# A change to a kernel

A Trainium2 kernel in Tile. Each change is traced through the code before it is run; then its result is given, and at the end why.

## The inputs

From the reference program:

~~~python
D_MODEL = 1024
BATCH = 1
SEQ = 1024
DEPTH = 1
RET_HEADS = D_MODEL // 256
RET_QK_DIM = D_MODEL
RET_V_DIM = 2 * D_MODEL
RET_HEAD_QK = RET_QK_DIM // RET_HEADS
RET_HEAD_V = RET_V_DIM // RET_HEADS
RET_CHUNK = 128
ROPE_BASE = 10000.0
GN_EPS = 1e-5
CONV_DIM = D_MODEL
CONV_WIDTH = 31
LN_EPS = 1e-5
RMS_EPS = 1e-6
IN_SPLITS = (RET_QK_DIM, RET_QK_DIM, RET_V_DIM, RET_V_DIM, CONV_DIM, CONV_DIM, CONV_DIM, D_MODEL, D_MODEL)
IN_WIDTH = sum(IN_SPLITS)
kernel_name = "hybrid_retention_conformer_gated_block"
_drawn_inputs = setup_inputs
def setup_inputs(seed: int = 0) -> dict:
    key = jax.random.key(seed)
    ks = jax.random.split(key, 16)
    f32 = jnp.float32
    x = jax.random.normal(ks[0], (BATCH, SEQ, D_MODEL), f32)
    c = jax.random.normal(ks[1], (BATCH, D_MODEL), f32)
    offsets = jax.random.randint(ks[2], (BATCH, 1), 0, 4096, dtype=jnp.int32)
    positions = offsets + jnp.arange(SEQ, dtype=jnp.int32)[None, :]
    w_ada = jax.random.normal(ks[3], (DEPTH, D_MODEL, 3 * D_MODEL), f32) * (0.1 * D_MODEL ** -0.5)
    b_ada = jax.random.normal(ks[4], (DEPTH, 3 * D_MODEL), f32) * 0.02
    pre_norm_g = 1.0 + 0.05 * jax.random.normal(ks[5], (DEPTH, D_MODEL), f32)
    w_in = jax.random.normal(ks[6], (DEPTH, D_MODEL, IN_WIDTH), f32) * D_MODEL ** -0.5
    conv_w = jax.random.normal(ks[7], (DEPTH, CONV_WIDTH, CONV_DIM), f32) * CONV_WIDTH ** -0.5
    conv_b = jax.random.normal(ks[8], (DEPTH, CONV_DIM), f32) * 0.02
    conv_ln_g = 1.0 + 0.05 * jax.random.normal(ks[9], (DEPTH, CONV_DIM), f32)
    conv_ln_b = jax.random.normal(ks[10], (DEPTH, CONV_DIM), f32) * 0.02
    w_ret_out = jax.random.normal(ks[11], (DEPTH, RET_V_DIM, D_MODEL), f32) * RET_V_DIM ** -0.5
    w_conv_out = jax.random.normal(ks[12], (DEPTH, CONV_DIM, D_MODEL), f32) * CONV_DIM ** -0.5
    w_out = jax.random.normal(ks[13], (DEPTH, D_MODEL, D_MODEL), f32) * D_MODEL ** -0.5
    post_norm_g = 1.0 + 0.05 * jax.random.normal(ks[14], (DEPTH, D_MODEL), f32)
    return {"x": x, "c": c, "positions": positions, "w_ada": w_ada, "b_ada": b_ada,
            "pre_norm_g": pre_norm_g, "w_in": w_in, "conv_w": conv_w, "conv_b": conv_b,
            "conv_ln_g": conv_ln_g, "conv_ln_b": conv_ln_b, "w_ret_out": w_ret_out,
            "w_conv_out": w_conv_out, "w_out": w_out, "post_norm_g": post_norm_g}
def setup_inputs(seed=0):
    import zlib
    import numpy as np
    out = dict(_drawn_inputs(seed))
    spreads = {}
    factors = {'pre_norm_g': 5.113,
     'conv_b': 8.0,
     'conv_ln_g': 8.0,
     'conv_ln_b': 36.022,
     'post_norm_g': 8.0}
    for name, (base, spread) in spreads.items():
        noise = np.random.default_rng([zlib.crc32(name.encode()), seed]).standard_normal(out[name].shape)
        drawn = base * np.exp(spread * noise) if base else spread * noise
        out[name] = __import__('jax').numpy.asarray(drawn.astype(out[name].dtype))
    for name, factor in factors.items():
        out[name] = (out[name] * factor).astype(out[name].dtype)
    return out
~~~

## The kernel

This version passes the check below. Parts that the changes do not touch are left out, as marked.

~~~python
from contextlib import ExitStack
import numpy as np
import concourse.bass as bass
import concourse.tile as tile
from concourse import mybir
from concourse._compat import with_exitstack
F32 = mybir.dt.float32
F32R = mybir.dt.float32r
I32 = mybir.dt.int32
AF = mybir.ActivationFunctionType
ALU = mybir.AluOpType
PSUM = bass.MemoryType.PSUM
DRAM = bass.MemoryType.DRAM
P = 128
S = 1024
D = 1024
KK = 8
H = 4
C = 256
NCH = S // C
CW = 31
LATER = 300
PAIRS = ((2, 4, 6), (0, 2))
WIDE = ((0,), (1,), (2, 3))
MAGIC = 12582912.0
TWO_PI = 6.283185307179586
Q0, K0, V0, ZR0, UV0, UG0, ZC0, GA0, GB0 = 0, 1024, 2048, 4096, 6144, 7168, 8192, 9216, 10240
GAMMA = [1.0 - 2.0 ** (-5 - h) for h in range(H)]
ROW_SHIFT, ROW_SCALE, ROW_PRE, ROW_CB, ROW_LNG, ROW_LNB, ROW_CW = 0, 1, 2, 3, 4, 5, 6
NROWS = 6 + CW
NIN = 11 * D
NCONST = 40
def shape_constants():
# ... lines 34 to 43 left out
    t[:, 34] = np.pi / 2
    return t.astype(np.float32)
def inv_two_pi_parts():
    v, parts = 1.0 / TWO_PI, []
    import math
    for _ in range(4):
        m, e = math.frexp(v)
        q = math.ldexp(float(round(m * 2 ** 12)), e - 12)
        parts.append(q)
        v -= q
    return parts
@with_exitstack
def block_kernel(ctx: ExitStack, tc: tile.TileContext, x, c, positions, w_ada, w_in, w_ret_out, w_conv_out,
                 w_out, chan, last, consts, out):
    nc = tc.nc
    V, A, G, T = nc.vector, nc.scalar, nc.gpsimd, nc.tensor
    x2, out2 = x[0], out[0]
    w_ada = w_ada[0].rearrange("(p k) n -> p k n", k=KK)
    w_ret, w_conv, w_o = w_ret_out, w_conv_out, w_out
    const = ctx.enter_context(tc.tile_pool(name="const", bufs=1))
    unit = ctx.enter_context(tc.tile_pool(name="unit", bufs=41))
    wst = ctx.enter_context(tc.tile_pool(name="wst", bufs=2))
    whl = ctx.enter_context(tc.tile_pool(name="whl", bufs=3))
    tmp = ctx.enter_context(tc.tile_pool(name="tmp", bufs=7))
    small = ctx.enter_context(tc.tile_pool(name="small", bufs=2))
    psum = ctx.enter_context(tc.tile_pool(name="psum", bufs=8, space=PSUM))
    dram = ctx.enter_context(tc.tile_pool(name="dram", bufs=1, space=DRAM))
    def U(dt=F32, shape=(P, 1024), name="u"):
        return unit.tile(list(shape), dt, name=name, tag="u")
    def TMP(dt=F32, shape=(P, 512), name="t"):
        return tmp.tile(list(shape), dt, name=name, tag="t")
    def PS(name="ps"):
        return psum.tile([P, 512], F32, name=name, tag="ps")
    def LD(name="ld"):
        return wst.tile([P, 1024], F32, name=name, tag="ld", bufs=2)
    def f(ap):
        return ap.bitcast(F32)
    cvec = const.tile([P, KK], F32, name="cvec")
    nc.sync.dma_start(out=cvec, in_=c)
    cst = const.tile([P, NCONST], F32, name="cst")
    nc.scalar.dma_start(out=cst, in_=consts)
    vec = const.tile([P, 8, NROWS], F32, name="vec")
    nc.scalar.dma_start(out=vec, in_=chan)
    ident = const.tile([P, P], F32, name="ident")
    G.memset(ident, 0.0)
    G.affine_select(out=ident, in_=ident, compare_op=ALU.not_equal, fill=1.0, base=0,
                    pattern=[[-1, P]], channel_multiplier=1)
    cmask = const.tile([P, P], F32, name="cmask")
# ... lines 92 to 94 left out
    onesr = const.tile([P, P], F32R, name="onesr")
    V.memset(f(onesr), 1.0)
    ones = f(onesr)
    nhalf = cst[:, 33:34]
    def split(src, hi, lo, lo_eng):
        A.copy(out=hi, in_=src)
        lo_eng.tensor_tensor(out=lo, in0=src, in1=f(hi), op=ALU.subtract)
    wcount = [0]
    def load_w(w, half, ci):
        st = wst.tile([P, 4, 256], F32, name="ws", tag="ws")
        nc.sync.dma_start(out=st, in_=w[ci, half])
        hi = whl.tile([P, 4, 256], F32R, name="wh", tag="wh")
        lo = whl.tile([P, 4, 256], F32R, name="wl", tag="wl")
        wcount[0] += 1
        split(st, hi, lo, G if wcount[0] <= 4 else V)
        return hi, lo
    def load_chunk(w, c0, half=0):
        return [load_w(w, half + i, c0 // 256) for i in range(2)]
    def mm3(ps, pairs, start, stop):
        n = len(pairs)
        for i, (a, b) in enumerate(pairs):
            T.matmul(ps, a[0], b[0], start=start and i == 0, stop=False)
            T.matmul(ps, a[0], b[1], start=False, stop=False)
            T.matmul(ps, a[1], b[0], start=False, stop=stop and i == n - 1)
    def proj_T(ch, src, cb, th, name):
        ps = PS(name)
        pairs = []
        for k in range(4 * len(ch)):
            hi, lo = ch[k // 4]
            cs = slice(cb * P, cb * P + P)
            ts = slice(th * 512, th * 512 + 512)
            pairs.append(((hi[:, k % 4, cs], lo[:, k % 4, cs]), (src[k][0][:, ts], src[k][1][:, ts])))
        mm3(ps, pairs, True, True)
        return ps
    def load_wide(w, c0, qk):
        hi, lo = load_w(w, qk % 2, c0 // 256 + qk // 2)
        return [t.rearrange("p (k x) n -> p k (x n)", x=2) for t in (hi, lo)]
    def wide_proj(w, c0, src, name, done, each):
        pss = [PS(name) for _ in range(8)]
        for pq in WIDE:
            ch = {qk: load_wide(w, c0, qk) for qk in pq}
            for tt in range(8):
                ts = slice(tt * P, tt * P + P)
                pairs = []
                for qk in pq:
                    for k in range(2):
                        s_ = src[2 * qk + k]
                        pairs.append(((s_[0][:, ts], s_[1][:, ts]), (ch[qk][0][:, k, :], ch[qk][1][:, k, :])))
                mm3(pss[tt], pairs, pq[0] == 0, pq[-1] == 3)
                if pq[-1] == 3:
                    done(tt, pss[tt])
                else:
                    each(tt)
    def proj_group(ch, src, tiles, name):
        pss = [PS(name) for _ in tiles]
        for k in range(KK):
            hi, lo = ch[k // 4]
            for ps, (cb, th) in zip(pss, tiles):
                cs = slice(cb * P, cb * P + P)
                ts = slice(th * 512, th * 512 + 512)
                mm3(ps, [((hi[:, k % 4, cs], lo[:, k % 4, cs]), (src[k][0][:, ts], src[k][1][:, ts]))],
                    k == 0, k == KK - 1)
        return pss
    bgq, bgp = [], []
    credit = {id(bgq): 0.0, id(bgp): 0.0}
    def pump(dve, pool=1.0):
        for q_, b_ in ((bgq, dve), (bgp, pool)):
            left = credit[id(q_)] + b_
            while q_ and left > 0:
                cost, fn = q_.pop(0)
                fn()
                left -= cost
            credit[id(q_)] = min(left, 0.0)
    def load_x(t):
        xx = U(name="x")
        nc.sync.dma_start(out=xx, in_=x2[t * P:(t + 1) * P, :])
        return xx
    def load_ada(s_, k):
        a_ = U(name="ada")
        nc.sync.dma_start(out=a_, in_=w_ada[:, k, s_ * 1024:(s_ + 1) * 1024])
        return a_
    adat = [load_ada(1, k) for k in range(8)] + [load_ada(0, k) for k in range(6)]
    xt = [load_x(t) for t in range(3)]
    adat += [load_ada(0, k) for k in range(6, 8)]
    xt.append(load_x(3))
    wg0 = load_chunk(w_in, UG0)
    xt += [load_x(t) for t in range(4, 8)]
    cbs = [TMP(F32, (P, 4, P), "cbs") for _ in range(2)]
    for k in range(KK):
        G.tensor_scalar(out=cbs[k // 4][:, k % 4, :], in0=ones, scalar1=cvec[:, k:k + 1], scalar2=1.0,
                        op0=ALU.mult, op1=ALU.mult)
    mps = [PS("mod") for _ in range(4)]
    mod = const.tile([P, 2, 8], F32, name="mod")
    Av = const.tile([P, 8], F32, name="Av")
    Bv = const.tile([P, 8], F32, name="Bv")
    for s_ in range(2):
# ... lines 191 to 214 left out
    ss = const.tile([P, KK], F32, name="ss")
    rs = const.tile([P, KK], F32, name="rs")
    hT = [(U(F32R, name="hh"), U(F32R, name="hl")) for k in range(KK)]
    def make_h(th):
        for t in range(th * 4, th * 4 + 4):
            junk = LD("junk")
            A.activation(out=junk, in_=xt[t], func=AF.Square, accum_out=ss[:, t:t + 1])
            V.tensor_scalar(out=rs[:, t:t + 1], in0=ss[:, t:t + 1], scalar1=1.0 / D, scalar2=1e-6,
                            op0=ALU.mult, op1=ALU.add)
            G.tensor_tensor(out=rs[:, t:t + 1], in0=rs[:, t:t + 1], in1=nhalf, op=ALU.pow)
            V.tensor_scalar(out=xt[t], in0=xt[t], scalar1=rs[:, t:t + 1], scalar2=None, op0=ALU.mult)
        for k in range(KK):
            sl = slice(th * 512, (th + 1) * 512)
            tp = PS("xtp")
            for j in range(4):
                T.transpose(tp[:, j * P:(j + 1) * P], xt[th * 4 + j][:, k * P:(k + 1) * P], ident)
            hi, lo = hT[k]
            h32 = TMP(name="h32")
            A.activation(out=hi[:, sl], in_=tp, func=AF.Identity, scale=Av[:, k:k + 1], bias=Bv[:, k:k + 1])
            if k % 2:
                A.activation(out=h32, in_=tp, func=AF.Identity, scale=Av[:, k:k + 1], bias=Bv[:, k:k + 1])
            else:
                V.tensor_scalar(out=h32, in0=tp, scalar1=Av[:, k:k + 1], scalar2=Bv[:, k:k + 1],
                                op0=ALU.mult, op1=ALU.add)
            V.tensor_tensor(out=lo[:, sl], in0=h32, in1=f(hi[:, sl]), op=ALU.subtract)
    cout_d = [dram.tile([P, 1024], F32, name=f"cout_d{i}") for i in range(8)]
    csum_d = dram.tile([P, 1024], F32, name="csum_d")
    mb_d = [dram.tile([P, 1024], F32, name=f"mb_d{i}") for i in range(8)]
    r_d = [dram.tile([P, 1024], F32, name=f"r_d{i}") for i in range(16)]
    csum = U(name="csum")
    ln_tasks = []
    def conv_tasks(i, a):
        st = {}
        def begin():
            st["o"] = U(name="co")
            V.tensor_scalar(out=st["o"], in0=a, scalar1=vec[:, i, ROW_CW + 30:ROW_CW + 31],
                            scalar2=vec[:, i, ROW_CB:ROW_CB + 1], op0=ALU.mult, op1=ALU.add)
        def tap(s_):
            k = 30 - s_
            with tc.high_priority(offset=-LATER):
                V.scalar_tensor_tensor(out=st["o"][:, s_:], in0=a[:, 0:1024 - s_],
                                       scalar=vec[:, i, ROW_CW + k:ROW_CW + k + 1], in1=st["o"][:, s_:],
                                       op0=ALU.mult, op1=ALU.add)
        def end():
            nc.sync.dma_start(out=cout_d[i], in_=st["o"])
            if i == 0:
                V.tensor_copy(out=csum, in_=st["o"])
            else:
                V.tensor_tensor(out=csum, in0=csum, in1=st["o"], op=ALU.add)
        bgq.append((1.0, begin))
        for s_ in range(1, CW):
            bgq.append((1.7, lambda s_=s_: tap(s_)))
        bgq.append((0.0, end))
        if i == 7:
            bgq.append((0.0, lambda: nc.sync.dma_start(out=csum_d, in_=csum)))
    gp_d = dram.tile([P, 1024], F32, name="gp_d")
    gst = {}
    def gate_task(k):
        if k == 0:
            gst["acc"] = U(name="gacc")
        a_ = LD("gada")
        nc.sync.dma_start(out=a_, in_=w_ada[:, k, 2048:3072])
        if k:
            V.scalar_tensor_tensor(out=gst["acc"], in0=a_, scalar=cvec[:, k:k + 1], in1=gst["acc"],
                                   op0=ALU.mult, op1=ALU.add)
        else:
            V.tensor_scalar(out=gst["acc"], in0=a_, scalar1=cvec[:, k:k + 1], scalar2=None, op0=ALU.mult)
    def gate_end():
        gacc = gst["acc"]
        lst = LD("lst")
        nc.sync.dma_start(out=lst[0:1, :], in_=last[0:1, :])
        V.tensor_tensor(out=gacc[0:1, :], in0=gacc[0:1, :], in1=lst[0:1, :], op=ALU.add)
        nc.sync.dma_start(out=gp_d, in_=gacc)
    def gate_rows():
        gacc, gpost = U(name="gacc2"), U(name="gpost")
        nc.sync.dma_start(out=gacc, in_=gp_d)
        nc.sync.dma_start(out=gpost, in_=last[1].partition_broadcast(P))
        for n in range(2):
            ps = PS("gate")
            sl = slice(n * 512, (n + 1) * 512)
            T.matmul(ps, ones, gacc[:, sl], start=True, stop=True)
            V.tensor_tensor(out=gpost[:, sl], in0=ps, in1=gpost[:, sl], op=ALU.mult)
        return gpost
    tr = {}
    def trig_begin():
        posi = U(I32, name="posi")
        nc.sync.dma_start(out=posi, in_=positions.partition_broadcast(P))
        ang = tr["a2"] = U(name="ang")
        V.tensor_copy(out=ang, in_=posi)
        V.tensor_scalar(out=ang, in0=ang, scalar1=cst[:, 32:33], scalar2=None, op0=ALU.mult)
        a1 = U(F32R, name="a1")
        A.copy(out=a1, in_=ang)
        tr["a1"] = f(a1)
        V.tensor_tensor(out=ang, in0=ang, in1=f(a1), op=ALU.subtract)
    cp = inv_two_pi_parts()
    def turns(src, n, red, first):
        src, cc = tr[src], cp[n]
        if first:
            tr["acc"], tr["t1"], tr["t2"] = U(name="tacc"), U(name="tr1"), U(name="tr2")
        acc, t1, t2 = tr["acc"], tr["t1"], tr["t2"]
# ... lines 315 to 321 left out
        V.tensor_scalar(out=t1, in0=src, scalar1=cc, scalar2=MAGIC, op0=ALU.mult, op1=ALU.add)
        V.tensor_scalar(out=t1, in0=t1, scalar1=-MAGIC, scalar2=None, op0=ALU.add)
        V.scalar_tensor_tensor(out=p_, in0=src, scalar=cc, in1=t1, op0=ALU.mult, op1=ALU.subtract)
        if not first:
            V.tensor_tensor(out=acc, in0=acc, in1=t2, op=ALU.add)
    def trig_end():
        acc, t1 = tr["acc"], tr["t1"]
        V.tensor_scalar(out=t1, in0=acc, scalar1=1.0, scalar2=MAGIC, op0=ALU.mult, op1=ALU.add)
        V.tensor_scalar(out=t1, in0=t1, scalar1=-MAGIC, scalar2=None, op0=ALU.add)
        V.tensor_tensor(out=acc, in0=acc, in1=t1, op=ALU.subtract)
        V.tensor_scalar(out=acc, in0=acc, scalar1=0.49999997, scalar2=-0.49999997, op0=ALU.min, op1=ALU.max)
        V.scalar_tensor_tensor(out=t1, in0=acc, scalar=-1.0, in1=acc, op0=ALU.mult, op1=ALU.max)
        tr["sin"], tr["cos"] = U(name="sinT"), U(name="cosT")
        A.activation(out=tr["sin"], in_=acc, func=AF.Sin, scale=6.2831850)
        A.activation(out=tr["cos"], in_=t1, func=AF.Sin, scale=-6.2831850, bias=cst[:, 34:35])
    bgp.append((4.0, trig_begin))
    for j, (src, n, red) in enumerate((("a1", 0, 1), ("a1", 1, 1), ("a2", 0, 1), ("a1", 2, 0), ("a2", 1, 0),
                                       ("a1", 3, 0), ("a2", 2, 0))):
        bgp.append((3.5 if red else 1.2, lambda src=src, n=n, red=red, j=j: turns(src, n, red, j == 0)))
    bgp.append((5.0, trig_end))
    def u_chunk(ci):
        wg = load_chunk(w_in, UG0 + 256 * ci) if ci else wg0
        sg = {}
        for th in range(2):
            if ci == 0:
                make_h(th)
            pss = proj_group(wg, hT, [(0, th), (1, th)], "pg") if ci == 0 else None
            for cb in range(2):
                ps = pss[cb] if ci == 0 else proj_T(wg, hT, cb, th, "pg")
                sg[cb, th] = TMP(name="sg")
                A.activation(out=sg[cb, th], in_=ps, func=AF.Sigmoid)
                if ci or (cb and th):
                    pump(4.0, 4.0)
        wv = load_chunk(w_in, UV0 + 256 * ci)
        for cb in range(2):
            a = U(name="a")
            for th in range(2):
                ps = proj_T(wv, hT, cb, th, "pu")
                V.tensor_tensor(out=a[:, th * 512:(th + 1) * 512], in0=ps, in1=sg[cb, th], op=ALU.mult)
                pump(3.2, 4.0)
            conv_tasks(2 * ci + cb, a)
    for ci in range(3):
        u_chunk(ci)
    while "cos" not in tr:
        pump(0.0, 5.0)
    sinT, cosT = tr["sin"], tr["cos"]
    def rot_proj(h, c0):
        ch = load_chunk(w_in, c0 + 256 * h)
        res, kf = [], []
        for th in range(2):
            sl = slice(th * 512, (th + 1) * 512)
            p1 = proj_T(ch, hT, 0, th, "pq1")
            p2 = proj_T(ch, hT, 1, th, "pq2")
            t_a, t_b, t_c, t_d = TMP(name="ta"), TMP(name="tb"), TMP(name="tcc"), TMP(name="td")
            if c0 == K0:
                kf.append(U(F32, (P, 2, 512), "kf"))
                f_a, f_c = kf[th][:, 0, :], kf[th][:, 1, :]
            else:
                f_a, f_c = t_a, t_c
            V.tensor_tensor(out=t_a, in0=p1, in1=cosT[:, sl], op=ALU.mult)
            V.tensor_tensor(out=t_c, in0=p1, in1=sinT[:, sl], op=ALU.mult)
            V.tensor_tensor(out=t_b, in0=p2, in1=sinT[:, sl], op=ALU.mult)
            V.tensor_tensor(out=t_d, in0=p2, in1=cosT[:, sl], op=ALU.mult)
            V.tensor_tensor(out=f_a, in0=t_a, in1=t_b, op=ALU.subtract)
            V.tensor_tensor(out=f_c, in0=t_c, in1=t_d, op=ALU.add)
            hi = U(F32R, (P, 2, 512), "qkh")
            lo = U(F32R, (P, 2, 512), "qkl")
            split(f_a, hi[:, 0, :], lo[:, 0, :], V)
            split(f_c, hi[:, 1, :], lo[:, 1, :], V)
            res.append((hi, lo))
            pump(4.5, 3.0)
        return (res, kf) if kf else res
    qk0 = (rot_proj(0, Q0), rot_proj(0, K0))
    u_chunk(3)
    def z_proj(h, o_tiles):
        for cz in range(2):
            ch = load_chunk(w_in, ZR0 + 512 * h + 256 * cz)
            for cb in range(2):
                eb = 2 * cz + cb
                for th in range(2):
                    ps = proj_T(ch, hT, cb, th, "pz")
                    sz = TMP(name="sz")
                    A.activation(out=sz, in_=ps, func=AF.Silu)
                    tp = PS("otp")
                    for j in range(4):
                        tt = th * 4 + j
                        T.transpose(tp[:, j * P:(j + 1) * P], o_tiles[tt // 2][:, tt % 2, eb * P:(eb + 1) * P], ident)
                    r = TMP(name="r")
                    V.tensor_tensor(out=r, in0=sz, in1=tp, op=ALU.mult)
                    nc.sync.dma_start(out=r_d[h * 4 + eb][:, th * 512:(th + 1) * 512], in_=r)
                    pump(3.3, 2.5)
    o_prev = None
    for h in range(H):
        q, kT = (rot_proj(h, Q0), rot_proj(h, K0)) if h else qk0
        if o_prev is not None:
            z_proj(h - 1, o_prev)
        kT, kf = kT
        kna = (U(F32R, (P, 4, 256), "knh"), U(F32R, (P, 4, 256), "knl"))
        knb = U(F32R, (P, 4, 256), "knx")
        kn = [(kna[0][:, t, :], kna[1][:, t, :]) if t < 4 else (knb[:, t - 4, :], knb[:, t - 2, :]) for t in range(6)]
        for tp_ in range(3):
            ps = PS("kn")
            for b in range(2):
                jt = tp_ * 2 + b
                for hf in range(2):
                    T.transpose(ps[:, b * 256 + hf * P:b * 256 + hf * P + P],
                                kf[jt // 4][:, hf, (jt % 4) * P:(jt % 4 + 1) * P], ident)
            if tp_ < 2:
                dh, dl = kna[0][:, 2 * tp_:2 * tp_ + 2, :], kna[1][:, 2 * tp_:2 * tp_ + 2, :]
            else:
                dh, dl = knb[:, 0:2, :], knb[:, 2:4, :]
            split(ps.rearrange("p (b n) -> p b n", n=256), dh, dl, V)
        sca = [U(F32R, name="sca") for _ in range(2)]
        scb = U(F32R, (P, 4, 256), "scb")
# ... lines 436 to 461 left out
        o_tiles, Sn = [], {}
# ... lines 463 to 483 left out
        vl = [U(F32R, (P, 2, 512), "vl") for _ in range(4)]
        def evac_v(tt, ps):
            tp_, b = tt // 2, tt % 2
            g_ = cst[:, h * 2 + b:h * 2 + b + 1]
            A.activation(out=vh[tp_][:, b, :], in_=ps, func=AF.Copy, scale=g_)
            V.scalar_tensor_tensor(out=vl[tp_][:, b, :], in0=ps, scalar=g_, in1=f(vh[tp_][:, b, :]),
                                   op0=ALU.mult, op1=ALU.subtract)
            if b:
                pump(3.3, 2.5)
                if tp_ in (2, 3):
                    state(tp_ - 2)
        wide_proj(w_in, V0 + 512 * h, hT, "pv", evac_v, lambda tt: pump(1.6, 1.2))
        for n in range(NCH):
# ... lines 497 to 499 left out
            for ib in range(2):
# ... lines 501 to 503 left out
                for jb in range(ib + 1):
                    vh_, vl_ = sc_t[n][jb]
                    isl = slice((ib - jb) * P, (ib - jb + 1) * P)
                    pairs.append(((vh_[:, isl], vl_[:, isl]), (vh[n][:, jb, :], vl[n][:, jb, :])))
                if n:
                    Sh, Sl = Sn[n]
                    isl = slice((tt % 4) * P, (tt % 4 + 1) * P)
                    for hf in range(2):
                        pairs.append(((q[n // 2][0][:, hf, isl], q[n // 2][1][:, hf, isl]),
                                      (Sh[:, hf, :], Sl[:, hf, :])))
                mm3(ps, pairs, True, True)
                st6 = small.tile([P, 6], F32, name="st6", tag="st6")
                mv = small.tile([P, 2], F32, name="mv", tag="mv")
                V.bn_stats(out=st6, in_=ps)
                V.bn_aggr(out=mv, in_=st6)
                rr = small.tile([P, 2], F32, name="rr", tag="rr")
                ec = 16 + h * 2 + ib
                V.tensor_scalar(out=rr[:, 0:1], in0=mv[:, 1:2], scalar1=cst[:, ec:ec + 1], scalar2=None, op0=ALU.add)
                G.tensor_tensor(out=rr[:, 0:1], in0=rr[:, 0:1], in1=nhalf, op=ALU.pow)
                V.tensor_scalar(out=rr[:, 1:2], in0=mv[:, 0:1], scalar1=rr[:, 0:1], scalar2=-1.0,
                                op0=ALU.mult, op1=ALU.mult)
                A.activation(out=o_tiles[tt // 2][:, tt % 2, :], in_=ps, func=AF.Identity,
                             scale=rr[:, 0:1], bias=rr[:, 1:2])
                pump(1.0, 0.5)
        o_prev = o_tiles
    pump(1e9, 1e9)
    pump(1e9, 1e9)
    mean = U(name="mean")
    sqs = U(name="sqs")
    rstd = U(name="rstd")
    csum2 = U(name="csum2")
    def ln_stats():
        nc.sync.dma_start(out=csum2, in_=csum_d)
        for th in range(2):
            ps = PS("mean")
            T.matmul(ps, ones, csum2[:, th * 512:(th + 1) * 512], start=True, stop=True)
            A.activation(out=mean[:, th * 512:(th + 1) * 512], in_=ps, func=AF.Copy, scale=1.0 / D)
    def ln_sq(i):
        d = LD("cld")
        nc.sync.dma_start(out=d, in_=cout_d[i])
        V.tensor_tensor(out=d, in0=d, in1=mean, op=ALU.subtract)
        if i == 0:
            A.activation(out=sqs, in_=d, func=AF.Square)
        else:
            A.activation(out=d, in_=d, func=AF.Square)
            V.tensor_tensor(out=sqs, in0=sqs, in1=d, op=ALU.add)
    v8 = const.tile([P, 8], F32, name="v8")
    def ln_rstd():
        for th in range(2):
# ... lines 553 to 559 left out
        V.tensor_scalar(out=v8, in0=v8, scalar1=1.0 / D, scalar2=1e-5, op0=ALU.mult, op1=ALU.add)
        G.tensor_tensor(out=v8, in0=v8, in1=nhalf.to_broadcast([P, 8]), op=ALU.pow)
        for th in range(2):
            dg = TMP(F32, (P, 4, P), "dg")
            dd = U(F32R, (P, 2, 4, P), "dd")
            V.tensor_tensor(out=dg, in0=ident.unsqueeze(1).to_broadcast([P, 4, P]),
                            in1=v8[:, th * 4:th * 4 + 4].unsqueeze(2).to_broadcast([P, 4, P]), op=ALU.mult)
            split(dg, dd[:, 0], dd[:, 1], V)
            rdiag.append(dd)
    rdiag = []
    def ln_spread():
        for th in range(2):
            ps = PS("rstd")
            for j in range(2):
                T.matmul(ps, onesr, rdiag[th][:, j].rearrange("p b n -> p (b n)"), start=(j == 0), stop=(j == 1))
            A.copy(out=rstd[:, th * 512:(th + 1) * 512], in_=ps)
    ln_tasks.append((1.0, ln_stats))
    for i in range(8):
        ln_tasks.append((2.4, lambda i=i: ln_sq(i)))
    ln_tasks.append((20.0, ln_rstd))
    bgp.extend(ln_tasks)
    for k in range(KK):
        bgp.append((1.3, lambda k=k: gate_task(k)))
    bgp.append((1.2, gate_end))
    z_proj(H - 1, o_prev)
    pump(1e9, 1e9)
    bT = []
    for ci in range(4):
        ch = load_chunk(w_in, ZC0 + 256 * ci)
        for cb in range(2):
            i = 2 * ci + cb
            szs = []
            for th in range(2):
                ps = proj_T(ch, hT, cb, th, "pzc")
                szs.append(TMP(name="szc"))
                A.activation(out=szs[th], in_=ps, func=AF.Silu)
            if i == 0:
                ln_spread()
            b0 = LD("b0")
            nc.sync.dma_start(out=b0, in_=cout_d[i])
            V.tensor_tensor(out=b0, in0=b0, in1=mean, op=ALU.subtract)
            V.tensor_tensor(out=b0, in0=b0, in1=rstd, op=ALU.mult)
            A.activation(out=b0, in_=b0, func=AF.Silu, scale=vec[:, i, ROW_LNG:ROW_LNG + 1],
                         bias=vec[:, i, ROW_LNB:ROW_LNB + 1])
            hi, lo = U(F32R, name="bh"), U(F32R, name="bl")
            for th in range(2):
                sl = slice(th * 512, (th + 1) * 512)
                sz = szs[th]
                V.tensor_tensor(out=sz, in0=sz, in1=b0[:, sl], op=ALU.mult)
                split(sz, hi[:, sl], lo[:, sl], V)
            bT.append((hi, lo))
    for ci in range(4):
        ch = load_chunk(w_in, GB0 + 256 * ci)
        sgb = {}
        for cb in range(2):
            for th in range(2):
                ps = proj_T(ch, hT, cb, th, "pgb")
                sgb[cb, th] = TMP(name="sgb")
                A.activation(out=sgb[cb, th], in_=ps, func=AF.Sigmoid)
        ch = load_chunk(w_conv, 256 * ci)
        for cb in range(2):
            for th in range(2):
                ps = proj_T(ch, bT, cb, th, "pyb")
                m = sgb[cb, th]
                V.tensor_tensor(out=m, in0=ps, in1=m, op=ALU.mult)
                nc.sync.dma_start(out=mb_d[2 * ci + cb][:, th * 512:(th + 1) * 512], in_=m)
    sga = []
    for ci in range(4):
        ch = load_chunk(w_in, GA0 + 256 * ci)
        if ci == 2:
            gpost = gate_rows()
        for cb in range(2):
            g_ = U(name="sga")
            for th in range(2):
                ps = proj_T(ch, hT, cb, th, "pga")
                A.activation(out=g_[:, th * 512:(th + 1) * 512], in_=ps, func=AF.Sigmoid)
            sga.append(g_)
    mT, acc_m = [], []
    def load_r(e):
        st = LD("rld")
        nc.sync.dma_start(out=st, in_=r_d[e])
        hi, lo = U(F32R, name="rh"), U(F32R, name="rl")
        split(st, hi, lo, V)
        return hi, lo
    for eh in range(2):
        rT = [load_r(eh * 8 + e) for e in range(3)]
        ch0 = load_chunk(w_ret, 0, half=2 * eh)
        rT += [load_r(eh * 8 + e) for e in range(3, 8)]
        for ci in range(4):
            ch = load_chunk(w_ret, 256 * ci, half=2 * eh) if ci else ch0
            order = [(0, 0), (0, 1), (1, 0), (1, 1)]
            pss = proj_group(ch, rT, order, "pya") if ci == 0 else None
            for cb, th in order:
                i = 2 * ci + cb
                sl = slice(th * 512, (th + 1) * 512)
                ps = pss.pop(0) if ci == 0 else proj_T(ch, rT, cb, th, "pya")
                y = TMP(name="ya")
                V.tensor_tensor(out=y, in0=ps, in1=sga[i][:, sl], op=ALU.mult)
                if eh == 0:
                    if th == 0:
                        acc_m.append(U(name="accm"))
                        mld = LD("mld")
                        nc.sync.dma_start(out=mld, in_=mb_d[i])
                    V.tensor_tensor(out=acc_m[i][:, sl], in0=mld[:, sl], in1=y, op=ALU.add)
                else:
                    if th == 0:
                        mT.append((U(F32R, name="mh"), U(F32R, name="ml")))
                    V.tensor_tensor(out=y, in0=acc_m[i][:, sl], in1=y, op=ALU.add)
                    split(y, mT[i][0][:, sl], mT[i][1][:, sl], V)
    xr = []
    for t in range(8):
        xr.append(U(name="xr"))
        nc.sync.dma_start(out=xr[t], in_=x2[t * P:(t + 1) * P, :])
    ys = [U(name="y") for _ in range(8)]
    ssp = const.tile([P, 8], F32, name="ssp")
    ssy = const.tile([P, 8, 3], F32, name="ssy")
    def square(t, ps, w, j):
        jk = TMP(name="jk")
        A.activation(out=jk[:, 0:w], in_=ps[:, 0:w], func=AF.Square, accum_out=ssy[:, t, j:j + 1])
    def evac_o(t, ps):
        square(t, ps, 512, 0)
        V.tensor_tensor(out=ys[t][:, 0:512], in0=ps, in1=gpost[:, 0:512], op=ALU.mult)
    wide_proj(w_o, 0, mT, "py", evac_o, lambda t: None)
    for ci in range(2, 4):
        ch = load_chunk(w_o, 256 * ci)
        for t in range(8):
            ps = PS("py")
            pairs = []
            ts = slice(t * P, t * P + P)
# ... lines 689 to 696 left out
            else:
                sst = small.tile([P, 1], F32, name="sst", tag="sst")
# ... lines 699 to 709 left out
def tiles_of(w):
    k, n = w.shape
    return np.ascontiguousarray(w.reshape(k // 512, 4, P, n // 256, 256).transpose(3, 0, 2, 1, 4))
def wide_tiles_of(w):
    k, n = w.shape
    return np.ascontiguousarray(w.reshape(k // 256, 2, P, n // 512, 512).transpose(3, 0, 2, 1, 4)).reshape(
        n // 256, 2, P, 4, 256)
def w_in_tiles(w):
    return np.concatenate([tiles_of(w[:, :V0]), wide_tiles_of(w[:, V0:ZR0]), tiles_of(w[:, ZR0:])])
def w_out_tiles(w):
    return np.concatenate([wide_tiles_of(w[:, :512]), tiles_of(w[:, 512:])])
def kernel(**inputs):
# ... lines 722 to 731 left out
        "w_in": w_in_tiles(i["w_in"][0]),
# ... lines 733 to 741 left out
    for name, a in arrays.items():
        a = np.ascontiguousarray(a)
        feeds[f"in_{name}"] = a
        args.append(nc.dram_tensor(f"in_{name}", a.shape, mybir.dt.from_np(a.dtype), kind="ExternalInput").ap())
    args.append(nc.dram_tensor("out_0", (1, S, D), F32, kind="ExternalOutput").ap())
# ... lines 747 to 751 left out
~~~

## The check

Each version is built for the chip and then run in the instruction-level simulator with its race detector on. The run must end, and the outputs must be finite and agree with the reference within bounds. A version can fail by a data race, a semaphore race, a deadlock, NaN or inf, wrong values, a read of memory that it has not written, or a refusal by the build. The simulator fills memory that was never written with NaN and refuses most reads of bytes that still belong to an earlier tile. Tile gives a tile its slot at its first write; tiles of one tag take their slots in the order in which the code first writes them, while other ready work may be reordered; a deadlock over slots is found when the kernel is built. The race detector takes semaphore waits and drains, with what follows from them, as order. Queue order serves between TensorE's matmuls and transposes, except in the row-tile case below; on another engine it does not order a compute instruction's write after an earlier compute instruction's read, whatever the distance. It also counts as data races, when nothing orders them, two engines on one PSUM bank and 32-partition quadrant, reads included; two matmuls from different row tiles of one tiling mode into one bank and quadrant; and two Pool instructions in which different Q7 cores both read or both write the same 16 partitions, the cores being counted from each operand's start partition. A wait on an engine's compute instruction covers its earlier compute instructions. Most reads of SBUF or PSUM bytes last written under another tensor's name are refused, padding included.

## Change 1, to the kernel above

~~~diff
--- before.py
+++ after.py
@@ -20,6 +20,7 @@
 NCH = S // C
 CW = 31
 LATER = 300
+PLAIN = 1
 PAIRS = ((2, 4, 6), (0, 2))
 WIDE = ((0,), (1,), (2, 3))
 MAGIC = 12582912.0
@@ -61,10 +62,10 @@
     w_ada = w_ada[0].rearrange("(p k) n -> p k n", k=KK)
     w_ret, w_conv, w_o = w_ret_out, w_conv_out, w_out
     const = ctx.enter_context(tc.tile_pool(name="const", bufs=1))
-    unit = ctx.enter_context(tc.tile_pool(name="unit", bufs=41))
+    unit = ctx.enter_context(tc.tile_pool(name="unit", bufs=37))
     wst = ctx.enter_context(tc.tile_pool(name="wst", bufs=2))
     whl = ctx.enter_context(tc.tile_pool(name="whl", bufs=3))
-    tmp = ctx.enter_context(tc.tile_pool(name="tmp", bufs=7))
+    tmp = ctx.enter_context(tc.tile_pool(name="tmp", bufs=8))
     small = ctx.enter_context(tc.tile_pool(name="small", bufs=2))
     psum = ctx.enter_context(tc.tile_pool(name="psum", bufs=8, space=PSUM))
     dram = ctx.enter_context(tc.tile_pool(name="dram", bufs=1, space=DRAM))
@@ -155,6 +156,64 @@
                 mm3(ps, [((hi[:, k % 4, cs], lo[:, k % 4, cs]), (src[k][0][:, ts], src[k][1][:, ts]))],
                     k == 0, k == KK - 1)
         return pss
+    def load_s(w, ci):
+        st = []
+        for half in range(2):
+            st.append(wst.tile([P, 4, 256], F32, name="ws", tag="ws"))
+            nc.sync.dma_start(out=st[half], in_=w[ci, half])
+        n0, n1 = slice(0, P), slice(P, 256)
+        a11, a21, a12, a22 = st[0][:, :, n0], st[0][:, :, n1], st[1][:, :, n0], st[1][:, :, n1]
+        wa = wst.tile([P, 2, 4, P], F32R, name="wa", tag="wa", bufs=1)
+        split(a11, wa[:, 0], wa[:, 1], V)
+        x1 = wst.tile([P, 4, 256], F32, name="x1", tag="xs", bufs=1)
+        V.tensor_tensor(out=x1[:, :, n0], in0=a21, in1=a22, op=ALU.add)
+        V.tensor_tensor(out=x1[:, :, n1], in0=x1[:, :, n0], in1=a11, op=ALU.subtract)
+        x2 = wst.tile([P, 4, 256], F32, name="x2", tag="xs2", bufs=1)
+        V.tensor_tensor(out=x2[:, :, n0], in0=a12, in1=x1[:, :, n1], op=ALU.subtract)
+        V.tensor_tensor(out=x2[:, :, n1], in0=a11, in1=a21, op=ALU.subtract)
+        res = []
+        for x in (x1, x2, st[1]):
+            hi = whl.tile([P, 4, 256], F32R, name="wh", tag="wh")
+            lo = whl.tile([P, 4, 256], F32R, name="wl", tag="wl")
+            split(x, hi, lo, V)
+            res.append((hi, lo))
+        sets = {"11": (wa[:, 0], wa[:, 1])}
+        for names, (hi, lo) in zip((("S1", "S2"), ("S4", "S3"), ("12", "22")), res):
+            for j, name in enumerate(names):
+                sets[name] = (hi[:, :, j * P:(j + 1) * P], lo[:, :, j * P:(j + 1) * P])
+        return sets
+    def strassen(wset, bset, name, evac, each):
+        def prod(ps, a, b, start):
+            hi, lo = wset[a]
+            for k in range(4):
+                bh, bl = bset[b][k]
+                for i, (l_, r_) in enumerate(((hi, bh), (hi, bl), (lo, bh))):
+                    T.matmul(ps, l_[:, k, :], r_, start=start and k == 0 and i == 0, stop=k == 3 and i == 2,
+                             skip_group_check=True)
+            each()
+        def kept(ps, what):
+            t = TMP(name=what)
+            A.copy(out=t, in_=ps)
+            return t
+        pa, pc, pb = PS(name + "a"), PS(name + "c"), PS(name + "b")
+        prod(pa, "11", "11", True)
+        p1 = kept(pa, "p1")
+        prod(pc, "S1", "T1", True)
+        p5 = kept(pc, "p5")
+        prod(pa, "S2", "T2", False)
+        u2 = kept(pa, "u2")
+        prod(pc, "S4", "22", False)
+        V.tensor_tensor(out=u2, in0=pc, in1=u2, op=ALU.add)
+        evac(0, 1, u2, u2)
+        prod(pa, "S3", "T3", False)
+        u3 = kept(pa, "u3")
+        V.tensor_tensor(out=u3, in0=u3, in1=p5, op=ALU.add)
+        evac(1, 1, u3, u3)
+        prod(pb, "12", "21", True)
+        V.tensor_tensor(out=p1, in0=pb, in1=p1, op=ALU.add)
+        evac(0, 0, p1, p1)
+        prod(pa, "22", "T4", False)
+        evac(1, 0, pa, p5)
     bgq, bgp = [], []
     credit = {id(bgq): 0.0, id(bgp): 0.0}
     def pump(dve, pool=1.0):
@@ -393,28 +452,9 @@
         return (res, kf) if kf else res
     qk0 = (rot_proj(0, Q0), rot_proj(0, K0))
     u_chunk(3)
-    def z_proj(h, o_tiles):
-        for cz in range(2):
-            ch = load_chunk(w_in, ZR0 + 512 * h + 256 * cz)
-            for cb in range(2):
-                eb = 2 * cz + cb
-                for th in range(2):
-                    ps = proj_T(ch, hT, cb, th, "pz")
-                    sz = TMP(name="sz")
-                    A.activation(out=sz, in_=ps, func=AF.Silu)
-                    tp = PS("otp")
-                    for j in range(4):
-                        tt = th * 4 + j
-                        T.transpose(tp[:, j * P:(j + 1) * P], o_tiles[tt // 2][:, tt % 2, eb * P:(eb + 1) * P], ident)
-                    r = TMP(name="r")
-                    V.tensor_tensor(out=r, in0=sz, in1=tp, op=ALU.mult)
-                    nc.sync.dma_start(out=r_d[h * 4 + eb][:, th * 512:(th + 1) * 512], in_=r)
-                    pump(3.3, 2.5)
-    o_prev = None
+    o_d = [dram.tile([P, 8, 512], F32, name=f"o_d{i}") for i in range(H)]
     for h in range(H):
         q, kT = (rot_proj(h, Q0), rot_proj(h, K0)) if h else qk0
-        if o_prev is not None:
-            z_proj(h - 1, o_prev)
         kT, kf = kT
         kna = (U(F32R, (P, 4, 256), "knh"), U(F32R, (P, 4, 256), "knl"))
         knb = U(F32R, (P, 4, 256), "knx")
@@ -525,7 +565,61 @@
                 A.activation(out=o_tiles[tt // 2][:, tt % 2, :], in_=ps, func=AF.Identity,
                              scale=rr[:, 0:1], bias=rr[:, 1:2])
                 pump(1.0, 0.5)
-        o_prev = o_tiles
+            nc.sync.dma_start(out=o_d[h][:, 2 * n:2 * n + 2, :], in_=o_tiles[n])
+    hT2 = {"11": [(hT[k][0][:, 0:512], hT[k][1][:, 0:512]) for k in range(4)],
+           "21": [(hT[k + 4][0][:, 0:512], hT[k + 4][1][:, 0:512]) for k in range(4)],
+           "22": [(hT[k + 4][0][:, 512:], hT[k + 4][1][:, 512:]) for k in range(4)],
+           "T1": [(hT[k][0][:, 512:], hT[k][1][:, 512:]) for k in range(4)],
+           "T2": [], "T3": [], "T4": []}
+    t1s = [U(F32, (P, 2, 512), "t1s") for _ in range(2)]
+    lh, rh_ = slice(0, 512), slice(512, 1024)
+    def sums_of(k):
+        x0, x1 = LD("x0"), LD("x1")
+        V.tensor_tensor(out=x0, in0=f(hT[k][0]), in1=f(hT[k][1]), op=ALU.add)
+        V.tensor_tensor(out=x1, in0=f(hT[k + 4][0]), in1=f(hT[k + 4][1]), op=ALU.add)
+        t1 = t1s[k // 2][:, k % 2, :]
+        V.tensor_tensor(out=t1, in0=x0[:, rh_], in1=x0[:, lh], op=ALU.subtract)
+        V.tensor_tensor(out=x0[:, lh], in0=x1[:, rh_], in1=x0[:, rh_], op=ALU.subtract)
+        V.tensor_tensor(out=x0[:, rh_], in0=x1[:, rh_], in1=t1, op=ALU.subtract)
+        V.tensor_tensor(out=x1[:, lh], in0=x1[:, lh], in1=x0[:, rh_], op=ALU.subtract)
+        for name, src in (("T3", x0[:, lh]), ("T2", x0[:, rh_]), ("T4", x1[:, lh])):
+            t = U(F32R, (P, 2, 512), name)
+            split(src, t[:, 0, :], t[:, 1, :], V)
+            hT2[name].append((t[:, 0, :], t[:, 1, :]))
+    for k in range(4):
+        sums_of(k)
+    sga_d = [dram.tile([P, 1024], F32, name=f"sga_d{i}") for i in range(8)]
+    sgb_d = [dram.tile([P, 1024], F32, name=f"sgb_d{i}") for i in range(8)]
+    b_d = [dram.tile([P, 1024], F32, name=f"b_d{i}") for i in range(8)]
+    def evac_g(dst):
+        def evac(i, th, src, t):
+            A.activation(out=t, in_=src, func=AF.Sigmoid)
+            nc.sync.dma_start(out=dst[i][:, th * 512:(th + 1) * 512], in_=t)
+        return evac
+    for ci in range(PLAIN):
+        ch = load_chunk(w_in, GA0 + 256 * ci)
+        for th in (1, 0):
+            for cb in range(2):
+                ps = proj_T(ch, hT, cb, th, "pga")
+                evac_g(sga_d)(2 * ci + cb, th, ps, TMP(name="sga"))
+                pump(3.3, 2.5)
+    for k in range(4):
+        split(t1s[k // 2][:, k % 2, :], *hT2["T1"][k], V)
+    for h in range(H):
+        for cz in range(2):
+            ws_ = load_s(w_in, (ZR0 + 512 * h) // 256 + cz)
+            oc = []
+            for th in range(2):
+                oc.append(U(F32, (P, 4, 256), "oc"))
+                nc.sync.dma_start(out=oc[th], in_=o_d[h][:, th * 4:th * 4 + 4, cz * 256:(cz + 1) * 256])
+            def evac_z(cb, th, src, t, h=h, cz=cz, oc=oc):
+                A.activation(out=t, in_=src, func=AF.Silu)
+                tp = PS("otp")
+                for j in range(4):
+                    T.transpose(tp[:, j * P:(j + 1) * P], oc[th][:, j, cb * P:(cb + 1) * P], ident)
+                V.tensor_tensor(out=t, in0=t, in1=tp, op=ALU.mult)
+                nc.sync.dma_start(out=r_d[h * 4 + 2 * cz + cb][:, th * 512:(th + 1) * 512], in_=t)
+            strassen(ws_, hT2, "pz", evac_z, lambda: pump(1.0, 1.0))
     pump(1e9, 1e9)
     pump(1e9, 1e9)
     mean = U(name="mean")
@@ -581,86 +675,67 @@
     for k in range(KK):
         bgp.append((1.3, lambda k=k: gate_task(k)))
     bgp.append((1.2, gate_end))
-    z_proj(H - 1, o_prev)
+    for c0, dst, name, first in ((GA0, sga_d, "pga", PLAIN), (GB0, sgb_d, "pgb", 0)):
+        for ci in range(first, 4):
+            ws_ = load_s(w_in, c0 // 256 + ci)
+            strassen(ws_, hT2, name, lambda cb, th, src, t, ci=ci, dst=dst: evac_g(dst)(2 * ci + cb, th, src, t),
+                     lambda: pump(1.2, 1.2))
     pump(1e9, 1e9)
-    bT = []
     for ci in range(4):
-        ch = load_chunk(w_in, ZC0 + 256 * ci)
+        ws_ = load_s(w_in, ZC0 // 256 + ci)
+        if ci == 0:
+            ln_spread()
+        bs_ = []
         for cb in range(2):
             i = 2 * ci + cb
-            szs = []
-            for th in range(2):
-                ps = proj_T(ch, hT, cb, th, "pzc")
-                szs.append(TMP(name="szc"))
-                A.activation(out=szs[th], in_=ps, func=AF.Silu)
-            if i == 0:
-                ln_spread()
-            b0 = LD("b0")
+            b0 = U(name="b0")
+            bs_.append(b0)
             nc.sync.dma_start(out=b0, in_=cout_d[i])
             V.tensor_tensor(out=b0, in0=b0, in1=mean, op=ALU.subtract)
             V.tensor_tensor(out=b0, in0=b0, in1=rstd, op=ALU.mult)
             A.activation(out=b0, in_=b0, func=AF.Silu, scale=vec[:, i, ROW_LNG:ROW_LNG + 1],
                          bias=vec[:, i, ROW_LNB:ROW_LNB + 1])
-            hi, lo = U(F32R, name="bh"), U(F32R, name="bl")
-            for th in range(2):
-                sl = slice(th * 512, (th + 1) * 512)
-                sz = szs[th]
-                V.tensor_tensor(out=sz, in0=sz, in1=b0[:, sl], op=ALU.mult)
-                split(sz, hi[:, sl], lo[:, sl], V)
-            bT.append((hi, lo))
-    for ci in range(4):
-        ch = load_chunk(w_in, GB0 + 256 * ci)
-        sgb = {}
-        for cb in range(2):
-            for th in range(2):
-                ps = proj_T(ch, hT, cb, th, "pgb")
-                sgb[cb, th] = TMP(name="sgb")
-                A.activation(out=sgb[cb, th], in_=ps, func=AF.Sigmoid)
-        ch = load_chunk(w_conv, 256 * ci)
-        for cb in range(2):
-            for th in range(2):
-                ps = proj_T(ch, bT, cb, th, "pyb")
-                m = sgb[cb, th]
-                V.tensor_tensor(out=m, in0=ps, in1=m, op=ALU.mult)
-                nc.sync.dma_start(out=mb_d[2 * ci + cb][:, th * 512:(th + 1) * 512], in_=m)
-    sga = []
-    for ci in range(4):
-        ch = load_chunk(w_in, GA0 + 256 * ci)
-        if ci == 2:
-            gpost = gate_rows()
-        for cb in range(2):
-            g_ = U(name="sga")
-            for th in range(2):
-                ps = proj_T(ch, hT, cb, th, "pga")
-                A.activation(out=g_[:, th * 512:(th + 1) * 512], in_=ps, func=AF.Sigmoid)
-            sga.append(g_)
+        def evac_zc(cb, th, src, t, ci=ci, bs_=bs_):
+            A.activation(out=t, in_=src, func=AF.Silu)
+            V.tensor_tensor(out=t, in0=t, in1=bs_[cb][:, th * 512:(th + 1) * 512], op=ALU.mult)
+            nc.sync.dma_start(out=b_d[2 * ci + cb][:, th * 512:(th + 1) * 512], in_=t)
+        strassen(ws_, hT2, "pzc", evac_zc, lambda: None)
     mT, acc_m = [], []
-    def load_r(e):
+    def load_r(src):
         st = LD("rld")
-        nc.sync.dma_start(out=st, in_=r_d[e])
+        nc.sync.dma_start(out=st, in_=src)
         hi, lo = U(F32R, name="rh"), U(F32R, name="rl")
         split(st, hi, lo, V)
         return hi, lo
-    for eh in range(2):
-        rT = [load_r(eh * 8 + e) for e in range(3)]
-        ch0 = load_chunk(w_ret, 0, half=2 * eh)
-        rT += [load_r(eh * 8 + e) for e in range(3, 8)]
+    order = [(0, 0), (0, 1), (1, 0), (1, 1)]
+    gpost = None
+    for part in range(3):
+        srcs = (r_d[0:8], r_d[8:16], b_d)[part]
+        w, half, gates = ((w_ret, 0, sga_d), (w_ret, 2, sga_d), (w_conv, 0, sgb_d))[part]
+        rT = [load_r(srcs[e]) for e in range(3)]
+        ch0 = load_chunk(w, 0, half=half)
+        rT += [load_r(srcs[e]) for e in range(3, 8)]
         for ci in range(4):
-            ch = load_chunk(w_ret, 256 * ci, half=2 * eh) if ci else ch0
-            order = [(0, 0), (0, 1), (1, 0), (1, 1)]
+            ch = load_chunk(w, 256 * ci, half=half) if ci else ch0
+            if part == 2 and ci == 2:
+                gpost = gate_rows()
             pss = proj_group(ch, rT, order, "pya") if ci == 0 else None
             for cb, th in order:
                 i = 2 * ci + cb
                 sl = slice(th * 512, (th + 1) * 512)
                 ps = pss.pop(0) if ci == 0 else proj_T(ch, rT, cb, th, "pya")
-                y = TMP(name="ya")
-                V.tensor_tensor(out=y, in0=ps, in1=sga[i][:, sl], op=ALU.mult)
-                if eh == 0:
+                if th == 0:
+                    gld = LD("gld")
+                    nc.sync.dma_start(out=gld, in_=gates[i])
+                if part == 0:
                     if th == 0:
                         acc_m.append(U(name="accm"))
-                        mld = LD("mld")
-                        nc.sync.dma_start(out=mld, in_=mb_d[i])
-                    V.tensor_tensor(out=acc_m[i][:, sl], in0=mld[:, sl], in1=y, op=ALU.add)
+                    V.tensor_tensor(out=acc_m[i][:, sl], in0=ps, in1=gld[:, sl], op=ALU.mult)
+                    continue
+                y = TMP(name="ya")
+                V.tensor_tensor(out=y, in0=ps, in1=gld[:, sl], op=ALU.mult)
+                if part == 1:
+                    V.tensor_tensor(out=acc_m[i][:, sl], in0=acc_m[i][:, sl], in1=y, op=ALU.add)
                 else:
                     if th == 0:
                         mT.append((U(F32R, name="mh"), U(F32R, name="ml")))
~~~

### Trace

1. The diff, hunk by hunk.
 - `PLAIN = 1` is added. `unit` goes from 41 to 37 slots and `tmp` from 7 to 8.
 - `load_s` is new: tags `ws`, `wa`, `xs`, `xs2`, `wh`, `wl`.
 - `strassen` is new: three PSUM tiles `pa`, `pc`, `pb`, and four TMP tiles per call.
 - `z_proj` leaves the head loop. `o_tiles` are stored to the new `o_d`.
 - `sums_of` builds T1 to T4. T1 overwrites the right halves of `hT[0..3]`.
 - Gates go to `sga_d` and `sgb_d`, and the conv branch goes to `b_d`.
 - The output products run in three parts over `r_d[0:8]`, `r_d[8:16]` and `b_d`.

2. Are the weight sums right? `a21` is `st[0][:, :, n1]`, that is K half 0 and output block 1. `a12` is K half 1 and block 0. So A[cb, K half] is named consistently.
 - `x1` holds S1 = a21+a22 and S2 = S1-a11.
 - `x2` holds S4 = a12-S2 and S3 = a11-a21.
 - `zip((("S1", "S2"), ("S4", "S3"), ("12", "22")), res)` matches the columns of `x1`, `x2` and `st[1]`.

3. Are the activation sums right? In `sums_of`, x0 = [B11|B12] and x1 = [B21|B22].
 - t1 = B12-B11.
 - `x0[:, lh]` = B22-B12 = T3. It reads x0's right half before that half is replaced.
 - `x0[:, rh_]` = B22-t1 = T2.
 - `x1[:, lh]` = B21-T2, which is the negative of the usual T4. The last product must therefore be added, and it is.

4. The recombination with PSUM bits.
 - `prod(pa, "11", "11", True)` clears the bank's bits at its first matmul, then accumulates P1. `p1` copies it.
 - `prod(pa, "S2", "T2", False)` adds, because the bits are still set: the Trainium skill's PSUM page says only TensorE changes them and `last_mm` has no effect. pa = P1+P6.
 - pc = P5, then P5+P3. So u2 = P1+P6+P5+P3 = C12, and `evac(0, 1, ...)` fits.
 - pa += P7. u3 = pa+p5 = C22.
 - pb = P2, so p1 = P1+P2 = C11.
 - pa += A22·(B21-T2) = C21, and `evac(1, 0, pa, p5)` fits. p5's last read was in u3, and the reuse is the same tile, so it is tracked.
 Each group stays alone in its bank, so no other `start=True` clears its bits. The algebra holds.

5. Does overwriting the right halves of `hT[0..3]` destroy a value needed later? B12 is read by `sums_of` and by the plain GA chunk through `proj_T(ch, hT, cb, th, "pga")`. Both come before `split(t1s[k // 2][:, k % 2, :], *hT2["T1"][k], V)`. Afterwards only `hT2` is used, and its keys 11, 21, 22 do not cover that half. The write-after-read is between tracked tiles. No later `proj_T` on hT remains: ZC, GA from ci=1, and GB all use `strassen`.

6. Operand legality. Matmul operands are F32R on both sides. `V.tensor_tensor(out=u2, in0=pc, in1=u2...)` has a single PSUM input. Pool gets no new PSUM operand. DMA touches only SBUF and DRAM. In `evac_z` the multiply takes one PSUM input, `tp`.

7. Small slots.
 - `ws` has 2 buffers for two halves.
 - `wh` and `wl` have 3 for three pairs, and the next `load_s` comes after all products of the current one. Its first pair can start once S1 and S2 are done.
 - LD has 2: `x0` and `x1` fill it and end before the next k. `gld` serves th 0 and 1 and then ends.
 - TMP: at most p1, p5, u2 and u3 with `dg` on top, in 8 slots.
 - PSUM: pa, pc, pb, one `otp` and a background tile are within 8.

8. Space: four unit slots fewer is -16 KiB. `wa`, `xs` and `xs2` add 4 KiB each and TMP adds 2 KiB. Net is -2 KiB per partition, so the passing kernel's fit still covers it.

9. Can 37 unit slots deadlock at h=0? DVE budget before it: 6.4 + 28.8 + 28.8 + 18 + 28.8 = 110.8, at 52 per convolution. So convs 0 and 1 are done and `a2..a7` plus one `co` are live: 7. Adding hT 16, csum 1, sin/cos 2, q 4, kT 4 and kf 2 gives 36. `knh` and `knl` make 38, above 37.

10. That counts in code order only. The remaining taps of conv 2 need only `a2` and the `co` already placed, so they are ready work that may be moved forward, with the csum add and the store. They free 2 slots, leaving 34, and knh and knl bring 36. `kf[0]` is finished at tp_=1, before `knb` is written at tp_=2. This point closes.

11. Further on: 16+1+2+4+4+5+3 = 35 with kn, and `sca` makes 37. `scb` needs one more, which exists if part of kT is finished by then. Those score lines, `vh` and `state` are left out, so this total cannot be formed.

12. What the change does to later heads: `o_prev`'s 4 tiles no longer span `rot_proj`, matching 41-37. But 8×3.3 of pump per head is gone, so convolutions linger. At h=1 the base is 19+10 = 29, plus about 6 for convolutions, and kn takes it to 37. This is tight, and look-ahead taps help again.

13. After the heads: hT 16, t1s 2, T2 to T4 12, csum 1 is 31, plus the last a's and a `co`. Visible budget is about 352 of 416, so about two a's: 34.
 - LN phase: 28 + mean, sqs, rstd, csum2 + gacc + 2 `dd` = 35.
 - ZC: 28+2+2+2 = 34.
 - Part 2: rT 16, mT up to 16, one accm, gpost is 34.
 - Final: mT 16, xr 8, ys 8, gpost is 33. All are below 37.

14. New DRAM reads. `o_d[h]` gets `2 * n:2 * n + 2` for n 0..3, all 8 rows, before `oc` reads it. `r_d` gets index h*4+2cz+cb with both th. `sga_d` gets ci 0 from the plain chunk and 1..3 from strassen. `sgb_d` and `b_d` get all eight. `w_in` index `(ZR0 + 512 * h) // 256 + cz` matches the old one. `ln_spread` follows `pump(1e9, 1e9)`, so `rdiag` is filled. Parts: the ret halves are summed in accm and conv is added last, giving the same sum.

15. Weighing. Arithmetic, initialisation and ordering close on printed lines. The riskiest new access is the T1 write over `hT`, closed by its place after the plain GA loop. What stays open is slot pressure in the unit pool at h=0 and h=1, where hidden lines decide. A deadlock is the main alternative. The forecast is a pass.

Verdict before the run: it passes the check (chance of passing: 68 in 100).

### Result

The version deadlocked.

~~~text
DeadlockException: Deadlock detected!
Tile x0_5189 (needed by I-5191, InstTensorTensor from kernel.py::578) is waiting for a slot of tag 'ld' of pool 'wst' (bufs=2); all of that tag's slots are held by x0_5172, x1_5173.
Tile vl_1918 (needed by I-2107, InstTensorScalarPtr from kernel.py::529) is waiting for a slot of tag 'u' of pool 'unit' (bufs=37); all of that tag's slots are held by a_1121, a_1181, a_1680, a_1740, a_923, cosT_722, csum_272, hh_223, hh_225, hh_227, hh_229, hh_231, hh_233, hh_235, hh_237, hl_224, hl_226, hl_228, hl_230, hl_232, hl_234, hl_236, hl_238, knh_1801, knl_1802, knx_1803, qkh_1310, qkh_1379, qkl_1311, qkl_1380, sca_1825, sca_1826, scb_1827, sinT_721, vh_1913, vh_1914, vl_1917.
Tile st_2208 (needed by I-2209, InstMatmult from kernel.py::117) is waiting for a slot of tag 'ps' of pool 'psum' (bufs=8); all of that tag's slots are held by pv_1923, pv_1924, pv_1925, pv_1926, pv_1927, pv_1928, st_2156, st_2166.
Tile ws_2908 (needed by I-2909, InstDMACopy from kernel.py::106) is waiting for a slot of tag 'ws' (without tag= or offset=, a tile's tag is its name) of pool 'wst' (bufs=2); all of that tag's slots are held by ws_2573, ws_2846.
Tile wh_2575 (needed by I-2577, InstTensorCopy from kernel.py::101) is waiting for a slot of tag 'wh' (without tag= or offset=, a tile's tag is its name) of pool 'whl' (bufs=3); all of that tag's slots are held by wh_2420, wh_2426, wh_2569.
If the tiles on a line above must be live at the same time, raise bufs= for their tag or give some of them another tag.
  line 822, in kernel: with tile.TileContext(nc, schedule_with_timeline_sim=True) as tc:
~~~

## Trying a fix

The `u` line lists 37 holders: 16 of hT, csum, sinT, cosT, five `a`, four query tiles, three kn, three score tiles, `vh_1913`, `vh_1914` and `vl_1917`. `evac_v` needs `vl_1918` and cannot drain its `pv` bank. The V evacuations need more than 37 slots at h=0, code that passed with 41. The fault is `bufs=37`: `o_prev` was not live there, so moving `z_proj` freed nothing. The `ld`, `ps`, `ws` and `wh` lines likely follow. This repair restores 41 within the old space. The new `wa`, `xs`, `xs2` slots and eighth TMP slot cost 14 KiB, so the three tags move into `unit`, whose later phases have room. Heads 1 to 3 also lost `z_proj`'s eight pumps each, keeping convolution tiles longer; these return.

~~~diff
--- before.py
+++ after.py
@@ -63,8 +63,8 @@
     w_ret, w_conv, w_o = w_ret_out, w_conv_out, w_out
     const = ctx.enter_context(tc.tile_pool(name="const", bufs=1))
-    unit = ctx.enter_context(tc.tile_pool(name="unit", bufs=37))
+    unit = ctx.enter_context(tc.tile_pool(name="unit", bufs=41))
     wst = ctx.enter_context(tc.tile_pool(name="wst", bufs=2))
     whl = ctx.enter_context(tc.tile_pool(name="whl", bufs=3))
-    tmp = ctx.enter_context(tc.tile_pool(name="tmp", bufs=8))
+    tmp = ctx.enter_context(tc.tile_pool(name="tmp", bufs=7))
     small = ctx.enter_context(tc.tile_pool(name="small", bufs=2))
     psum = ctx.enter_context(tc.tile_pool(name="psum", bufs=8, space=PSUM))
@@ -164,10 +164,10 @@
         n0, n1 = slice(0, P), slice(P, 256)
         a11, a21, a12, a22 = st[0][:, :, n0], st[0][:, :, n1], st[1][:, :, n0], st[1][:, :, n1]
-        wa = wst.tile([P, 2, 4, P], F32R, name="wa", tag="wa", bufs=1)
+        wa = U(F32R, (P, 2, 4, P), "wa")
         split(a11, wa[:, 0], wa[:, 1], V)
-        x1 = wst.tile([P, 4, 256], F32, name="x1", tag="xs", bufs=1)
+        x1 = U(F32, (P, 4, 256), "x1")
         V.tensor_tensor(out=x1[:, :, n0], in0=a21, in1=a22, op=ALU.add)
         V.tensor_tensor(out=x1[:, :, n1], in0=x1[:, :, n0], in1=a11, op=ALU.subtract)
-        x2 = wst.tile([P, 4, 256], F32, name="x2", tag="xs2", bufs=1)
+        x2 = U(F32, (P, 4, 256), "x2")
         V.tensor_tensor(out=x2[:, :, n0], in0=a12, in1=x1[:, :, n1], op=ALU.subtract)
         V.tensor_tensor(out=x2[:, :, n1], in0=a11, in1=a21, op=ALU.subtract)
@@ -456,4 +456,6 @@
     for h in range(H):
         q, kT = (rot_proj(h, Q0), rot_proj(h, K0)) if h else qk0
+        for _ in range(8 if h else 0):
+            pump(3.3, 2.5)
         kT, kf = kT
         kna = (U(F32R, (P, 4, 256), "knh"), U(F32R, (P, 4, 256), "knl"))
~~~

Head 0 has the slots and code order that passed, and later heads have the old pump schedule without `o_prev`. Space is 164 KiB for `unit` and 14 KiB for TMP, with no new `wst` tags, equal to the passing kernel. The heaviest later count is about 38 of 41: 28 for hT and T2 to T4, four statistics tiles, gacc, two `dd`, three from `load_s`. Seven TMP slots cover four per product. Left-out tiles and a second fault behind the deadlock, such as accuracy, remain the risk. Chance of passing: 83 in 100.

The patched version passed the check.

The run confirms that the six edits, in three hunks, together pass; none was tested alone, and the patched version was not run on a chip. For the check, the patch cures the fault. It gives up the cut of `unit` to 37, the eighth TMP slot and the separate slots of `wa`, `xs` and `xs2`. The forecast's "four per product" is false: `strassen` makes four TMP tiles per call, which holds seven products.

## Why change 1 failed

The deciding rule is in the check's statement: tiles of one tag are first written in code order. A `co` that would let a waiting convolution run and free its `a` therefore cannot overtake an earlier tile of that tag that lacks a slot. Before the change `bufs=41` protected these lines, with code that was the same in head 0.

On a chip. The build stops while the instructions are being ordered, so no program exists and nothing reaches a chip.

The trace in hindsight. Steps 9 to 11 stood at the right place, head 0, and step 12 moved past it to the later heads. Step 9's 110.8 and 52 recount correctly, and step 10's finished conv 2 agrees with the message. But step 11 reached 37 at `sca` and stopped at "this total cannot be formed". A warning estimate could be formed from printed lines: even with kT and kf gone, 16+1+2+4+5+3+3 is 34, and the four tiles of `vl = [U(F32R, (P, 2, 512), "vl") for _ in range(4)]`, if live together with these, make 38 before any `vh` is counted.

Step 12 justified the cut by "matching 41-37", a saving that head 0 never had. It saw that 8×3.3 of pump per head was gone, then relied on "look-ahead taps help again". Taps can run ahead only once their `co` has a slot. Step 15 named deadlock as the main alternative but forecast a pass. The failing build did not reach step 13's later `unit` counts; the patched version got through those phases, but with 41 slots and three more `unit` tiles per `load_s`, so whether 37 would do there is not run.

To carry over. When a pool loses slots because some tiles were removed, recount the peak at a point where those tiles were never live, here the first head. Count long-lived inputs of queued background work as held until the queued task's own new tile can get its slot in code order.
